# Rescheduling the sample-state update, its output and store, and the squares sum in the gated-delta state pass

A Trainium2 kernel in raw Bass, reviewed for correctness before it was run.

## The reference

~~~python
import math
import jax
import jax.numpy as jnp
from jax import lax
import numpy as np
D_MODEL = 1024
BATCH = 1
SEQ = 1024
DEPTH = 2
DEC_BATCH = 8
DEC_SEQ = 1
PAST_LEN = 4096
PAGE_SIZE = 128
N_AB = (DEPTH + 1) // 2
N_C = DEPTH // 2
SB_HEADS = 8
SB_HEAD_DIM = 64
SB_WIDTH = SB_HEADS * SB_HEAD_DIM
SB_BLOCK = 128
SB_LOGIT_BIAS_INIT = -8.0
GDN_HEADS = 4
GDN_DK = 128
GDN_DV = 128
GDN_WIDTH = GDN_HEADS * GDN_DV
GDN_CONV_DIM = GDN_HEADS * (2 * GDN_DK + GDN_DV)
CONV_W = 4
GDN_CHUNK = 64
AB_SIZES = (SB_WIDTH, SB_WIDTH, SB_WIDTH, SB_WIDTH, GDN_CONV_DIM, GDN_WIDTH, GDN_HEADS, GDN_HEADS)
AB_IN = 4 * SB_WIDTH + GDN_CONV_DIM + GDN_WIDTH + 2 * GDN_HEADS
AB_OUT = SB_WIDTH + GDN_WIDTH
RET_HEADS = 4
RET_DK = D_MODEL // RET_HEADS
RET_DV = 2 * D_MODEL // RET_HEADS
RET_WIDTH = RET_HEADS * RET_DV
RET_CHUNK = 128
ROPE_BASE = 10000.0
C_SIZES = (RET_HEADS * RET_DK, RET_HEADS * RET_DK, RET_WIDTH, RET_WIDTH)
C_IN = 2 * RET_HEADS * RET_DK + 2 * RET_WIDTH
MEM_LEN = 256
XA_HEADS = 4
XA_HEAD_DIM = D_MODEL // XA_HEADS
NORM_EPS = 1e-6
kernel_name = 'hybrid_stickbreak_gdn_retention_memxattn_step'
def rms_norm(x, g):
    xf = x.astype(jnp.float32)
    y = xf * lax.rsqrt(jnp.mean(xf * xf, axis=-1, keepdims=True) + NORM_EPS)
    return y.astype(x.dtype) * g
def l2_normalize(x):
    return x * lax.rsqrt(jnp.sum(x * x, axis=-1, keepdims=True) + NORM_EPS)
def split_last(x, sizes):
    return jnp.split(x, np.cumsum(sizes)[:-1].tolist(), axis=-1)
def to_chunks(a, c):
    b, t = a.shape[0], a.shape[1]
    a = a.reshape((b, t // c, c) + a.shape[2:])
    return jnp.moveaxis(a, (1, 2), (0, 3))
def from_chunks(a):
    n, b, h, c = a.shape[:4]
    return jnp.moveaxis(a, (0, 3), (1, 2)).reshape((b, n * c, h) + a.shape[4:])
def rotary(x, pos):
    half = x.shape[-1] // 2
    inv = ROPE_BASE ** (-jnp.arange(half, dtype=jnp.float32) / half)
    ang = pos.astype(jnp.float32)[:, None] * inv[None, :]
    cos = jnp.cos(ang)[None, :, None, :]
    sin = jnp.sin(ang)[None, :, None, :]
    x1, x2 = x[..., :half], x[..., half:]
    return jnp.concatenate([x1 * cos - x2 * sin, x2 * cos + x1 * sin], axis=-1)
def causal_conv(x_new, buf, w):
    xx = jnp.concatenate([buf.astype(x_new.dtype), x_new], axis=1)
    y = lax.conv_general_dilated(xx, w[:, None, :].astype(xx.dtype), window_strides=(1,), padding='VALID',
                                 dimension_numbers=('NWC', 'WIO', 'NWC'), feature_group_count=xx.shape[-1])
    return y, xx[:, xx.shape[1] - (CONV_W - 1):]
def stick_breaking_block(q, k, v, bias, q_pos, k_pos):
    z = (jnp.einsum('bqhd,bkhd->bhqk', q, k).astype(jnp.float32) * (SB_HEAD_DIM ** -0.5)
         + bias.astype(jnp.float32)[None, :, None, None])
    mask = k_pos[None, :] < q_pos[:, None]
    log_keep = jnp.where(mask, jax.nn.log_sigmoid(-z), 0.0)
    between = lax.cumsum(log_keep, axis=3, reverse=True) - log_keep
    a = jnp.where(mask, jnp.exp(jax.nn.log_sigmoid(z) + between), 0.0)
    return jnp.einsum('bhqk,bkhd->bqhd', a.astype(v.dtype), v)
def stick_breaking(q, k_all, v_all, bias, q_pos):
    b, t, h, d = q.shape
    k_pos = jnp.arange(k_all.shape[1])
    if t <= SB_BLOCK:
        return stick_breaking_block(q, k_all, v_all, bias, q_pos, k_pos)
    nb = t // SB_BLOCK
    qb = jnp.moveaxis(q.reshape(b, nb, SB_BLOCK, h, d), 1, 0)
    pb = q_pos.reshape(nb, SB_BLOCK)
    ob = lax.map(lambda xs: stick_breaking_block(xs[0], k_all, v_all, bias, xs[1], k_pos), (qb, pb))
    return jnp.moveaxis(ob, 0, 1).reshape(b, t, h, d)
def gated_delta_chunked(q, k, v, g, beta, s0, chunk):
    qc, kc, vc = to_chunks(q, chunk), to_chunks(k, chunk), to_chunks(v, chunk)
    gc = jnp.cumsum(to_chunks(g, chunk), axis=-1)
    bc = to_chunks(beta, chunk)
    tril = jnp.tril(jnp.ones((chunk, chunk), dtype=bool))
    stril = jnp.tril(jnp.ones((chunk, chunk), dtype=bool), -1)
    decay = jnp.exp(jnp.where(tril, gc[..., :, None] - gc[..., None, :], -jnp.inf))
    kb = kc * bc[..., None]
    eye = jnp.eye(chunk, dtype=jnp.float32)
    lower = eye + jnp.where(stril, jnp.einsum('nbhid,nbhjd->nbhij', kb, kc) * decay, 0.0)
    tmat = lax.linalg.triangular_solve(lower, jnp.broadcast_to(eye, lower.shape), left_side=True,
                                       lower=True, unit_diagonal=True)
    u = jnp.einsum('nbhij,nbhje->nbhie', tmat, vc * bc[..., None])
    w = jnp.einsum('nbhij,nbhjd->nbhid', tmat, kb * jnp.exp(gc)[..., None])
    def step(s, xs):
        qi, ki, ui, wi, gi, di = xs
        v_new = ui - jnp.einsum('bhcd,bhde->bhce', wi, s)
        attn = jnp.einsum('bhid,bhjd->bhij', qi, ki) * di
        o = (jnp.einsum('bhcd,bhde->bhce', qi * jnp.exp(gi)[..., None], s)
             + jnp.einsum('bhij,bhje->bhie', attn, v_new))
        g_last = gi[..., -1:]
        s = (s * jnp.exp(g_last)[..., None]
             + jnp.einsum('bhcd,bhce->bhde', ki * jnp.exp(g_last - gi)[..., None], v_new))
        return s, o
    s, o = lax.scan(step, s0, (qc, kc, u, w, gc, decay))
    return from_chunks(o), s
def retention_chunked(q, k, v, s0, chunk):
    h = q.shape[2]
    lg = jnp.log1p(-jnp.exp2(-5.0 - jnp.arange(h, dtype=jnp.float32)))
    idx = jnp.arange(chunk, dtype=jnp.float32)
    diff = idx[:, None] - idx[None, :]
    dmask = jnp.where(diff >= 0, jnp.exp(lg[:, None, None] * jnp.maximum(diff, 0.0)), 0.0)
    xi = jnp.exp(lg[:, None] * (idx + 1.0))[..., None]
    zeta = jnp.exp(lg[:, None] * (chunk - 1.0 - idx))[..., None]
    g_chunk = jnp.exp(lg * chunk)[:, None, None]
    qc, kc, vc = to_chunks(q, chunk), to_chunks(k, chunk), to_chunks(v, chunk)
    def step(s, xs):
        qi, ki, vi = xs
        inner = jnp.einsum('bhid,bhjd->bhij', qi, ki) * dmask
        o = jnp.einsum('bhij,bhje->bhie', inner, vi) + jnp.einsum('bhcd,bhde->bhce', qi * xi, s)
        s = g_chunk * s + jnp.einsum('bhcd,bhce->bhde', ki * zeta, vi)
        return s, o
    s, o = lax.scan(step, s0, (qc, kc, vc))
    return from_chunks(o), s
def mem_xattn(h, mk, mv, wq, wo):
    b, t, _ = h.shape
    q = (h @ wq).reshape(b, t, XA_HEADS, XA_HEAD_DIM)
    s = jnp.einsum('bthd,bmhd->bhtm', q, mk).astype(jnp.float32) * (XA_HEAD_DIM ** -0.5)
    p = jax.nn.softmax(s, axis=-1).astype(mv.dtype)
    o = jnp.einsum('bhtm,bmhd->bthd', p, mv).reshape(b, t, XA_HEADS * XA_HEAD_DIM)
    return o @ wo
def ab_mixer(h, pos, past_k, past_v, conv_buf, s0, w_in, sb_bias, conv_w, a_log, dt_bias, norm_g, w_out):
    b, t, _ = h.shape
    sb_q, sb_k, sb_v, sb_z, qkv, g_z, g_a, g_b = split_last(h @ w_in, AB_SIZES)
    shp = (b, t, SB_HEADS, SB_HEAD_DIM)
    k_rows, v_rows = sb_k.reshape(shp), sb_v.reshape(shp)
    k_all = jnp.concatenate([past_k.astype(k_rows.dtype), k_rows], axis=1)
    v_all = jnp.concatenate([past_v.astype(v_rows.dtype), v_rows], axis=1)
    o_sb = stick_breaking(sb_q.reshape(shp), k_all, v_all, sb_bias, pos).reshape(b, t, SB_WIDTH) * jax.nn.silu(sb_z)
    conv_out, conv_tail = causal_conv(qkv, conv_buf, conv_w)
    gq, gk, gv = jnp.split(jax.nn.silu(conv_out).astype(jnp.float32), [GDN_HEADS * GDN_DK, 2 * GDN_HEADS * GDN_DK], axis=-1)
    gq = l2_normalize(gq.reshape(b, t, GDN_HEADS, GDN_DK)) * (GDN_DK ** -0.5)
    gk = l2_normalize(gk.reshape(b, t, GDN_HEADS, GDN_DK))
    gv = gv.reshape(b, t, GDN_HEADS, GDN_DV)
    beta = jax.nn.sigmoid(g_b.astype(jnp.float32))
    g = -jnp.exp(a_log.astype(jnp.float32)) * jax.nn.softplus(g_a.astype(jnp.float32) + dt_bias.astype(jnp.float32))
    o_g, s_new = gated_delta_chunked(gq, gk, gv, g, beta, s0.astype(jnp.float32), min(GDN_CHUNK, t))
    o_g = rms_norm(o_g, norm_g.astype(jnp.float32)).reshape(b, t, GDN_WIDTH).astype(h.dtype) * jax.nn.silu(g_z)
    y = jnp.concatenate([o_sb, o_g], axis=-1) @ w_out
    return y, k_rows, v_rows, conv_tail, s_new.astype(s0.dtype)
def c_mixer(h, pos, s0, w_in, norm_g, w_out):
    b, t, _ = h.shape
    q, k, v, z = split_last(h @ w_in, C_SIZES)
    q = rotary(q.reshape(b, t, RET_HEADS, RET_DK).astype(jnp.float32), pos)
    k = rotary(k.reshape(b, t, RET_HEADS, RET_DK).astype(jnp.float32), pos) * (RET_DK ** -0.5)
    v = v.reshape(b, t, RET_HEADS, RET_DV).astype(jnp.float32)
    o, s_new = retention_chunked(q, k, v, s0.astype(jnp.float32), min(RET_CHUNK, t))
    o = rms_norm(o, norm_g.astype(jnp.float32)).reshape(b, t, RET_WIDTH).astype(h.dtype) * jax.nn.silu(z)
    return o @ w_out, s_new.astype(s0.dtype)
def trunk(x, sb_past_k, sb_past_v, conv_bufs, gdn_states, ret_states, mem_k, mem_v,
          norm_mix_g, norm_xa_g, w_in_ab, sb_logit_bias, conv_w_gdn, gdn_a_log, gdn_dt_bias, gdn_norm_g, w_out_ab,
          w_in_c, ret_norm_g, w_out_c, xa_wq, xa_wo, norm_final_g):
    pos = sb_past_k.shape[2] + jnp.arange(x.shape[1])
    ks, vs, convs, gdns, rets = [], [], [], [], []
    for layer in range(DEPTH):
        i = layer // 2
        h = rms_norm(x, norm_mix_g[layer])
        if layer % 2 == 0:
            y, k_rows, v_rows, conv_tail, s_gdn = ab_mixer(
                h, pos, sb_past_k[i], sb_past_v[i], conv_bufs[i], gdn_states[i], w_in_ab[i], sb_logit_bias[i],
                conv_w_gdn[i], gdn_a_log[i], gdn_dt_bias[i], gdn_norm_g[i], w_out_ab[i])
            ks.append(k_rows)
            vs.append(v_rows)
            convs.append(conv_tail)
            gdns.append(s_gdn)
        else:
            y, s_ret = c_mixer(h, pos, ret_states[i], w_in_c[i], ret_norm_g[i], w_out_c[i])
            rets.append(s_ret)
        x = x + y
        x = x + mem_xattn(rms_norm(x, norm_xa_g[layer]), mem_k[layer], mem_v[layer], xa_wq[layer], xa_wo[layer])
    return (rms_norm(x, norm_final_g), jnp.stack(ks), jnp.stack(vs), jnp.stack(gdns), jnp.stack(convs), jnp.stack(rets))
def setup_inputs(seed: int = 0) -> dict:
    key = jax.random.key(seed)
    keys = iter(jax.random.split(key, 40))
    f32 = jnp.float32
    n_pages = PAST_LEN // PAGE_SIZE
    n_phys = (DEC_BATCH * n_pages * 5) // 4
    def nrm(shape, scale):
        return jax.random.normal(next(keys), shape, f32) * scale
    inp = {}
    inp['x_prompt'] = nrm((BATCH, SEQ, D_MODEL), 1.0)
    inp['x_sample'] = nrm((DEC_BATCH, DEC_SEQ, D_MODEL), 1.0)
    inp['mem_prompt'] = nrm((BATCH, MEM_LEN, D_MODEL), 1.0)
    inp['cache_sb_k'] = nrm((N_AB, n_phys, PAGE_SIZE, SB_HEADS, SB_HEAD_DIM), 1.0)
    inp['cache_sb_v'] = nrm((N_AB, n_phys, PAGE_SIZE, SB_HEADS, SB_HEAD_DIM), 1.0)
    inp['state_gdn'] = nrm((N_AB, DEC_BATCH, GDN_HEADS, GDN_DK, GDN_DV), GDN_DK ** -0.5)
    inp['state_gdn_conv'] = nrm((N_AB, DEC_BATCH, CONV_W - 1, GDN_CONV_DIM), 1.0)
    inp['state_ret'] = nrm((N_C, DEC_BATCH, RET_HEADS, RET_DK, RET_DV), 0.5)
    inp['cache_mem_k'] = nrm((DEPTH, DEC_BATCH, MEM_LEN, XA_HEADS, XA_HEAD_DIM), 1.0)
    inp['cache_mem_v'] = nrm((DEPTH, DEC_BATCH, MEM_LEN, XA_HEADS, XA_HEAD_DIM), 1.0)
    perm = jax.random.permutation(next(keys), n_phys)
    inp['page_table'] = perm[:DEC_BATCH * n_pages].reshape(DEC_BATCH, n_pages).astype(jnp.int32)
    inp['norm_mix_g'] = 1.0 + nrm((DEPTH, D_MODEL), 0.02)
    inp['norm_xa_g'] = 1.0 + nrm((DEPTH, D_MODEL), 0.02)
    inp['w_in_ab'] = nrm((N_AB, D_MODEL, AB_IN), D_MODEL ** -0.5)
    inp['sb_logit_bias'] = SB_LOGIT_BIAS_INIT + nrm((N_AB, SB_HEADS), 0.25)
    inp['conv_w_gdn'] = nrm((N_AB, CONV_W, GDN_CONV_DIM), CONV_W ** -0.5)
    inp['gdn_a_log'] = jnp.log(jax.random.uniform(next(keys), (N_AB, GDN_HEADS), f32, 1.0, 16.0))
    dt = jnp.exp(jax.random.uniform(next(keys), (N_AB, GDN_HEADS), f32, math.log(1e-3), math.log(1e-1)))
    inp['gdn_dt_bias'] = dt + jnp.log(-jnp.expm1(-dt))
    inp['gdn_norm_g'] = 1.0 + nrm((N_AB, GDN_DV), 0.02)
    inp['w_out_ab'] = nrm((N_AB, AB_OUT, D_MODEL), AB_OUT ** -0.5)
    inp['w_in_c'] = nrm((N_C, D_MODEL, C_IN), D_MODEL ** -0.5)
    inp['ret_norm_g'] = 1.0 + nrm((N_C, RET_DV), 0.02)
    inp['w_out_c'] = nrm((N_C, RET_WIDTH, D_MODEL), RET_WIDTH ** -0.5)
    inp['xa_wq'] = nrm((DEPTH, D_MODEL, D_MODEL), D_MODEL ** -0.5)
    inp['xa_wk'] = nrm((DEPTH, D_MODEL, D_MODEL), D_MODEL ** -0.5)
    inp['xa_wv'] = nrm((DEPTH, D_MODEL, D_MODEL), D_MODEL ** -0.5)
    inp['xa_wo'] = nrm((DEPTH, D_MODEL, D_MODEL), D_MODEL ** -0.5)
    inp['norm_final_g'] = 1.0 + nrm((D_MODEL,), 0.02)
    return inp
def reference(x_prompt, x_sample, mem_prompt, cache_sb_k, cache_sb_v, state_gdn, state_gdn_conv, state_ret,
              cache_mem_k, cache_mem_v, page_table, norm_mix_g, norm_xa_g, w_in_ab, sb_logit_bias, conv_w_gdn,
              gdn_a_log, gdn_dt_bias, gdn_norm_g, w_out_ab, w_in_c, ret_norm_g, w_out_c, xa_wq, xa_wk, xa_wv,
              xa_wo, norm_final_g):
    bp, mlen = mem_prompt.shape[0], mem_prompt.shape[1]
    mem_k_prompt = jnp.einsum('bmd,lde->lbme', mem_prompt, xa_wk).reshape(DEPTH, bp, mlen, XA_HEADS, XA_HEAD_DIM)
    mem_v_prompt = jnp.einsum('bmd,lde->lbme', mem_prompt, xa_wv).reshape(DEPTH, bp, mlen, XA_HEADS, XA_HEAD_DIM)
    dt = x_prompt.dtype
    empty_kv = jnp.zeros((N_AB, bp, 0, SB_HEADS, SB_HEAD_DIM), dt)
    conv0 = jnp.zeros((N_AB, bp, CONV_W - 1, GDN_CONV_DIM), dt)
    gdn0 = jnp.zeros((N_AB, bp, GDN_HEADS, GDN_DK, GDN_DV), dt)
    ret0 = jnp.zeros((N_C, bp, RET_HEADS, RET_DK, RET_DV), dt)
    y_prompt, sb_k_prompt, sb_v_prompt, gdn_state_prompt, gdn_conv_prompt, ret_state_prompt = trunk(
        x_prompt, empty_kv, empty_kv, conv0, gdn0, ret0, mem_k_prompt, mem_v_prompt,
        norm_mix_g, norm_xa_g, w_in_ab, sb_logit_bias, conv_w_gdn, gdn_a_log, gdn_dt_bias, gdn_norm_g, w_out_ab,
        w_in_c, ret_norm_g, w_out_c, xa_wq, xa_wo, norm_final_g)
    n_seq, n_pages = page_table.shape
    past_k = cache_sb_k[:, page_table].reshape(N_AB, n_seq, n_pages * PAGE_SIZE, SB_HEADS, SB_HEAD_DIM)
    past_v = cache_sb_v[:, page_table].reshape(N_AB, n_seq, n_pages * PAGE_SIZE, SB_HEADS, SB_HEAD_DIM)
    y_sample, sb_k_sample, sb_v_sample, gdn_state_sample, gdn_conv_sample, ret_state_sample = trunk(
        x_sample, past_k, past_v, state_gdn_conv, state_gdn, state_ret, cache_mem_k, cache_mem_v,
        norm_mix_g, norm_xa_g, w_in_ab, sb_logit_bias, conv_w_gdn, gdn_a_log, gdn_dt_bias, gdn_norm_g, w_out_ab,
        w_in_c, ret_norm_g, w_out_c, xa_wq, xa_wo, norm_final_g)
    return (y_prompt, y_sample, sb_k_prompt, sb_v_prompt, gdn_state_prompt, gdn_conv_prompt, ret_state_prompt,
            mem_k_prompt, mem_v_prompt, sb_k_sample, sb_v_sample, gdn_state_sample, gdn_conv_sample, ret_state_sample)
_drawn_inputs = setup_inputs
def setup_inputs(seed=0):
    import zlib
    import numpy as np
    out = dict(_drawn_inputs(seed))
    spreads = {}
    factors = {'cache_sb_k': 5.942,
     'cache_sb_v': 4.908,
     'norm_xa_g': 8.0,
     'sb_logit_bias': 8.0,
     'gdn_norm_g': 5.293,
     'ret_norm_g': 6.082,
     'norm_final_g': 3.102}
    for name, (base, spread) in spreads.items():
        noise = np.random.default_rng([zlib.crc32(name.encode()), seed]).standard_normal(out[name].shape)
        drawn = base * np.exp(spread * noise) if base else spread * noise
        out[name] = jnp.asarray(drawn.astype(out[name].dtype))
    for name, factor in factors.items():
        out[name] = (out[name] * factor).astype(out[name].dtype)
    return out
~~~

## The kernel before

This version passed the check below.

Parts that the change does not touch are left out, as marked.

~~~python
import concourse.bass as bass
import numpy as np
from concourse import mybir
from contextlib import ExitStack
D = 1024
T = 1024
S = 8
NT = T + S
MEM = 256
PAST_PAGES = 32
PAGE = 128
N_PHYS = 320
SBH, SBD = 8, 64
GH = 4
XH, XD = 4, 256
RH = 4
KT = D // 128
NCH = 3
CH = NT // NCH
CHUNK = 128
NCK = T // CHUNK
EPS = 1e-6
CLIP = 40.0
GDN_SCALE = 128 ** -0.5
AB_Q, AB_K, AB_GATES, AB_V, AB_QKV = 0, 4, 8, 9, 13
AB_Z = 25
AB_GZ = 29
AB_TILES = 33
C_Q, C_K, C_V, C_PLAIN, C_Z, C_TILES = 0, 8, 16, 32, 32, 48
CONST = {}
# ... lines 31 to 36 left out
CONST_W = _at
# ... lines 38 to 68 left out
RETC_W = 128 + 128 + 3
# ... lines 70 to 82 left out
class Kit:
    used = ()
    def semaphore(self, name):
        s = self.nc.alloc_semaphore(name)
# ... lines 87 to 117 left out
def linear(k, w, w0, n_tiles, hi, lo, load=None, norm=None, fresh=None, funcs=(), out=None, resid=None, sumsq=False,
# ... lines 119 to 121 left out
    SLOTS = 4
    SUM_BANK = 3
    with ExitStack() as ctx:
        def sb(name, shape, dt=f32):
            return ctx.enter_context(nc.sbuf_tensor(k.name(name), shape, dt))
        def one(name):
            return k.semaphore(k.name(name))
# ... lines 129 to 346 left out
def final_norm(k, g, g_col, out):
    k.recycle()
    nc, ALU, f32, ps = k.nc, k.ALU, k.f32, k.ps
    SLOTS = 4
    with ExitStack() as ctx:
        def sb(name, shape):
            return ctx.enter_context(nc.sbuf_tensor(k.name(name), shape, f32))
        rstd = sb("rstd", [128, NT])
        y = sb("y", [128, SLOTS, NT])
        sum_done, log_done, r_done, y_done = (k.semaphore(k.name(n)) for n in ("sum_done", "log_done", "r_done", "y_done"))
        stored = [k.semaphore(k.name(f"stored{u}")) for u in range(SLOTS)]
# ... lines 358 to 382 left out
def load_split(k, src, src0, hi, lo, tokens):
    k.recycle()
    nc, ALU, f32 = k.nc, k.ALU, k.f32
    SLOTS = 4
    with ExitStack() as ctx:
        y = ctx.enter_context(nc.sbuf_tensor(k.name("in_raw"), [128, SLOTS, tokens], f32))
        loaded = [k.semaphore(k.name(f"loaded{u}")) for u in range(SLOTS)]
        hi_done = k.semaphore(k.name("hi_done"))
        lo_done = k.semaphore(k.name("lo_done"))
# ... lines 392 to 409 left out
SB_STEPS = [(u, c, i) for u in range(2) for c in range(2) for i in range(4 * c + 3, -1, -1)]
def sb_prompt(k, ab, og, bias, copies):
    k.recycle()
    nc, ALU, AF, f32, f32r, ps = k.nc, k.ALU, k.AF, k.f32, k.f32r, k.ps
    NS = len(SB_STEPS)
    PAIRS = SBH // 2
# ... lines 416 to 418 left out
    NZ = 6
    ZB, OB = 0, NZ
    PREP_1, PREP_0 = 2, 14
    TRANSPOSES = ((14, 0, OB + 1), (18, 1, OB))
    NA = NS - len(ends)
# ... lines 424 to 428 left out
    with ExitStack() as ctx:
        def sb(name, shape, dt=f32):
            return ctx.enter_context(nc.sbuf_tensor(k.name(name), shape, dt))
        def sem(name):
            return k.semaphore(k.name(name))
# ... lines 434 to 721 left out
W_PLAIN, W_SILU, W_MEM = 2, 1, 4
W_ORDER = (("plain", 0, 0), ("mem", 0, 1), ("plain", 1, 2), ("mem", 1, 0), ("silu", 0, 1), ("mem", 2, 2),
           ("mem", 3, 1))
def weave(k, early0, w_ab, hi, lo, ab, w_mem, m_hi, m_lo, mem_kv, og, cache_k, cache_v, page_table, bias):
    k.recycle(0)
    nc, ALU, AF, f32, f32r, ps = k.nc, k.ALU, k.AF, k.f32, k.f32r, k.ps
    NP, G = PAST_PAGES, 4
    NJ = NP // G
    W = NP * SBH
    SUF = 10
    NPOS = len(W_ORDER)
    A_BANK, M_BANK, SUMB, OB, CB = 0, 3, 5, 6, 7
    with ExitStack() as ctx:
        def sb(name, shape, dt=f32):
            return ctx.enter_context(nc.sbuf_tensor(k.name(name), shape, dt))
        def sem(name):
            return k.semaphore(k.name(name))
# ... lines 739 to 760 left out
        NE = AB_V - early0
# ... lines 762 to 766 left out
        RAW = [pos % 2 for pos in range(NPOS)]
        SLOT = [x[2] for x in W_ORDER]
        BANK = [M_BANK + n % 2 if kind == "mem" else A_BANK for kind, n, _ in W_ORDER]
# ... lines 770 to 920 left out
        def _(act):
# ... lines 922 to 937 left out
            def evacuate(s, first, pos):
                kind, n, _ = W_ORDER[pos]
                st = store_slot(kind, n)
                act.wait_ge(mm_done, NPOS * s + pos + 1)
                if first and pos == 0:
                    for e in range(3):
                        act.wait_ge(early_stored[e], 16 * len(range(e, NE, 3)))
                if kind == "mem":
                    if not first or n >= 2:
                        act.wait_ge(stored[st], 16 * (2 * s + n // 2))
                    act.copy(m_stage[:, n % 2, :], ps[:, M_BANK + n % 2, 0:MEM]).then_inc(evac_done, 1)
                    act.wait_ge(evac_done, NPOS * s + pos + 1)
                    act.dma_start(dram_tile(mem_kv, W_MEM * s + n), m_stage[:, n % 2, :]).then_inc(stored[st], 16)
                else:
                    if not first:
                        act.wait_ge(stored[st], 16 * s)
                    act.activation(stage[:, st, :].rearrange("p (c n) -> p c n", c=NCH), ps[:, A_BANK:A_BANK + 3, 0:CH],
                                   AF.Silu if kind == "silu" else AF.Copy).then_inc(evac_done, 1)
                    act.wait_ge(evac_done, NPOS * s + pos + 1)
                    t = AB_Z + s if kind == "silu" else AB_V + W_PLAIN * s + n
                    act.dma_start(dram_tile(ab, t), stage[:, st, :]).then_inc(stored[st], 16)
            for n in range(NE):
                act.wait_ge(early_mm, n + 1)
# ... lines 961 to 1058 left out
def gdn_front(k, ab, conv, conv_w, conv_buf, conv_s):
    k.recycle()
    nc, ALU, AF, f32, ps = k.nc, k.ALU, k.AF, k.f32, k.ps
    N, NQK, TAPS, GROUP = 3 * GH, 2 * GH, 4, 2
    OUTS = 4
    HALVES = T // 512
    with ExitStack() as ctx:
        def sb(name, shape):
            return ctx.enter_context(nc.sbuf_tensor(k.name(name), shape, f32))
        def sem(name):
            return k.semaphore(k.name(name))
# ... lines 1070 to 1081 left out
        silu_done, silu_v_done, silu_s_done, sq_done, ss_done, log_done, r_done, y_done, v_stored, tail_stored = (
            sem(n) for n in ("silu", "silu_v", "silu_s", "sq", "ss", "log", "r", "y", "v_st", "tail_st"))
        stored = [sem(f"st{u}") for u in range(OUTS)]
        block = ctx.enter_context(nc.Block())
        order = [g for pair in zip(range(NQK // GROUP), range(NQK // GROUP, N // GROUP)) for g in pair]
# ... lines 1087 to 1206 left out
def gdn(k, ab, conv, og, gains, a_log, dt_bias, state_in, state_p, state_s):
    nc, ALU, AF, f32, ps = k.nc, k.ALU, k.AF, k.f32, k.ps
    NG = NCK * GH
    NP = 2 * GH
    with ExitStack() as ctx:
        def sb(name, shape):
            return ctx.enter_context(nc.sbuf_tensor(k.name(name), shape, f32))
# ... lines 1214 to 1217 left out
        with nc.sbuf_tensor(k.name("gc_rows"), [128, NG, 128], f32) as gc_rows:
            gdn_gates(k, ab, a_log, dt_bias, beta, cols, gs, gc_rows)
            gdn_inverse(k, conv, beta, cols, gc_rows, w_all, u_all, attn_all, qe_all, kd_all)
        gdn_states(k, conv, og, gains, ab, cols, gs, state_in, state_p, state_s, w_all, u_all, attn_all, qe_all,
                   kd_all)
def gdn_gates(k, ab, a_log, dt_bias, beta, cols, gs, gc_rows):
    k.recycle()
    nc, ALU, AF, f32, ps = k.nc, k.ALU, k.AF, k.f32, k.ps
    NG, NTT = NCK * GH, NCK + 1
    with ExitStack() as ctx:
        def sb(name, shape):
            return ctx.enter_context(nc.sbuf_tensor(k.name(name), shape, f32))
        def sem(name):
            return k.semaphore(k.name(name))
# ... lines 1232 to 1337 left out
def gdn_inverse(k, conv, beta, cols, gc_rows, w_all, u_all, attn_all, qe_all, kd_all):
    k.recycle()
    nc, ALU, AF, f32, ps = k.nc, k.ALU, k.AF, k.f32, k.ps
    NP = 2 * GH
    LEVELS = 7
    with ExitStack() as ctx:
        def sb(name, shape):
            return ctx.enter_context(nc.sbuf_tensor(k.name(name), shape, f32))
        def sem(name):
            return k.semaphore(k.name(name))
# ... lines 1348 to 1445 left out
                            dve.wait_ge(tt_done, nth(LEVELS * i + n - 1, half))
                            dve.tensor_tensor(tt[:, j, :], tt[:, j, :], half_bank(2, half), ALU.subtract).then_inc(tt_done, 1)
                    if n == 0:
                        later()
            loop(dve, NCK // 2, body)
        @block.gpsimd
        def _(pool):
            def body(i, first):
                pool.wait_ge(col_done, 2 * i + 2)
                for n in range(LEVELS):
                    if n >= 2 or not first:
                        pool.wait_ge(m1_done, nth(LEVELS * i + n - 2, 1))
                    pool.tensor_tensor(bm[:, n % 2], mask(level[n]), bc(col[:, 3, :]), ALU.mult).then_inc(bm_done, 1)
            loop(pool, NCK // 2, body)
        @block.scalar
        def _(act):
            def body(i, first):
                span = bass.ds(NP * i, NP)
                act.wait_ge(clip_done, i + 1)
                act.activation(dec[:, :, :], dec[:, :, :], AF.Exp).then_inc(exp_done, 1)
                if not first:
                    act.wait_ge(qe_done, i)
                act.activation(er[:, :, :], gc_rows[:, span, :], AF.Exp).then_inc(er_done, 1)
                act.wait_ge(col_done, 2 * i + 2)
                act.wait_ge(vt_done, i + 1)
                for j in range(NP):
                    last = act.activation(vb[:, j, :], bank(3, j), AF.Copy, scale=col[:, 3, j:j + 1])
                last.then_inc(vb_done, 1)
                act.wait_ge(w_done, i + 1)
                act.copy(w_all[:, span, :], banks(3)).then_inc(wc_done, 1)
                act.wait_ge(u_done, i + 1)
                act.copy(u_all[:, span, :], banks(0)).then_inc(uc_done, 1)
            loop(act, NCK // 2, body)
        @block.tensor
        def _(pe):
            def eight(b, lhs, rhs, done, transpose=False):
                for j in range(NP):
                    if transpose:
                        last = pe.transpose(bank(b, j), lhs(j), k.c("ident"))
                    else:
                        last = pe.matmul(bank(b, j), lhs(j), rhs(j), start=True, stop=True)
                last.then_inc(done, 1)
            def four_of(half, b, lhs, rhs, done):
                for j in range(4 * half, 4 * half + 4):
                    last = pe.matmul(bank(b, j), lhs(j), rhs(j), start=True, stop=True)
                last.then_inc(done, 1)
            def body(i, first):
                of = lambda x: (lambda j: x[:, j, :])
                inp = lambda x: (lambda j: prob(x, j))
                eye = lambda j: k.c("ident")
                pe.wait_ge(loaded, 48 * (i + 1))
                if not first:
                    pe.wait_ge(uc_done, i)
                    pe.wait_ge(wc_done, i)
                eight(0, inp(kk), inp(kk), kk_done)
                eight(1, inp(kk), inp(q), qk_done)
                eight(2, inp(kk), None, kt_done, True)
                eight(3, inp(v), None, vt_done, True)
                pe.wait_ge(a0_done, i + 1)
                for n in range(LEVELS):
                    for half in range(2):
                        if n >= 1:
                            pe.wait_ge(t_done, nth((LEVELS - 1) * i + n - 1, half))
                        four_of(half, 0, of(a0), eye if n == 0 else of(t_), p1_done)
                    for half in range(2):
                        pe.wait_ge(m1_done, nth(LEVELS * i + n, half))
                        if n >= 1:
                            pe.wait_ge(tt_done, nth(LEVELS * i + n - 1, half))
                        if 1 <= n < LEVELS - 1:
                            if n == 1 and half == 0:
                                pe.wait_ge(attn_done, i + 1)
                            four_of(half, 1, of(tt), of(m1), p2_done)
                    if n == 0:
                        pe.wait_ge(kd_done, i + 1)
                        pe.wait_ge(kbe_done, i + 1)
                    for half in range(2):
                        four_of(half, 2, of(m1), eye if n == 0 else of(tt), p3_done)
                pe.wait_ge(tt_done, nth(LEVELS * i + LEVELS - 1, 1))
                pe.wait_ge(vb_done, i + 1)
                eight(3, of(kbe), of(tt), w_done)
                eight(0, of(tt), of(vb), u_done)
            loop(pe, NCK // 2, body)
def gdn_states(k, conv, og, gains, ab, cols, gs, state_in, state_p, state_s, w_all, u_all, attn_all, qe_all, kd_all):
    k.recycle()
    nc, ALU, AF, f32, ps = k.nc, k.ALU, k.AF, k.f32, k.ps
    assert NCK == 2 * GH
    with ExitStack() as ctx:
        def sb(name, shape):
            return ctx.enter_context(nc.sbuf_tensor(k.name(name), shape, f32))
        def sem(name):
            return k.semaphore(k.name(name))
        s = sb("state", [128, 2, GH, 128])
        se = sb("state_decayed", [128, GH, 128])
        vn = sb("v_new", [128, 2, GH, 128])
        gate = sb("gdn_gate", [128, GH, NT])
        sq, r, y, out = (sb(n, [128, 2, GH, 128]) for n in ("gn_sq", "gn_r", "gn_y", "gn_out"))
        st = sb("sample_states", [128, GH, S, 128])
        qkv = sb("sample_qkv", [128, 3 * GH, S])
        kb, vb = sb("sample_k_scaled", [128, GH, S]), sb("sample_v_scaled", [128, GH, S])
        s_done, ws_done, vn_done, ds_done, se_done, o_done, p_stored, gate_in = (
            sem(n) for n in ("s", "ws", "vn", "ds", "se", "o", "p_st", "gate_in"))
        sq_done, ss_done, log_done, r_done, y_done, out_done = (sem(n) for n in ("sq", "ss", "log", "r", "y", "out"))
        qkv_in, scaled_done, decayed, rows_done, st_done, so_done, st_stored = (
            sem(n) for n in ("qkv_in", "scaled", "decayed", "rows", "st", "so", "st_st"))
        st_in = [sem(f"st_in{h}") for h in range(GH)]
        out_stored = [sem("out_st0"), sem("out_st1")]
        samples_out = ps[:, 4, 0:GH * S].rearrange("p (h s) -> p h s", h=GH)
        def width(c):
            return CHUNK if c < NCK else S
        def chunk_out(c):
            return ps[:, 1 + c % 2, :].rearrange("p (h n) -> p h n", h=GH) if c < NCK else samples_out
        def sums(c):
            return ps[:, 7, 0:GH * width(c)].rearrange("p (h n) -> p h n", h=GH)
        block = ctx.enter_context(nc.Block())
        @block.sync
        def _(sp):
            def store_out(c):
                sp.wait_ge(out_done, c + 1)
                sp.dma_start(og[GH:2 * GH, :, CHUNK * c:CHUNK * c + width(c)].rearrange("t p n -> p t n"),
                             out[:, c % 2, :, 0:width(c)]).then_inc(out_stored[c % 2], 16)
            sp.dma_start(qkv[:, :, :], conv[:, :, T:NT].rearrange("t p n -> p t n")).then_inc(qkv_in, 16)
            sp.dma_start(st[:, 0], state_in[:, 0].rearrange("s p n -> p s n")).then_inc(st_in[0], 16)
            sp.dma_start(gate[:, :, :], ab[AB_GZ:AB_GZ + GH].rearrange("t p n -> p t n")).then_inc(gate_in, 16)
            for h in range(1, GH):
                sp.dma_start(st[:, h], state_in[:, h].rearrange("s p n -> p s n")).then_inc(st_in[h], 16)
            for c in range(NCK):
                if c >= 1:
                    store_out(c - 1)
                if c % 2:
                    sp.wait_ge(st_done, c // 2 + 1)
                    sp.dma_start(state_s[:, c // 2].rearrange("s p n -> p s n"), st[:, c // 2]).then_inc(st_stored, 16)
            sp.wait_ge(s_done, NCK + 1)
            sp.dma_start(state_p, s[:, NCK % 2]).then_inc(p_stored, 16)
            store_out(NCK - 1)
            store_out(NCK)
            sp.wait_ge(p_stored, 16)
            sp.wait_ge(st_stored, 16 * GH)
            sp.wait_ge(out_stored[0], 16 * (NCK // 2 + 1))
            sp.wait_ge(out_stored[1], 16 * (NCK // 2))
        @block.tensor
        def _(pe):
            def squares_sum(c):
                pe.wait_ge(sq_done, c + 1)
                if c >= 1:
                    pe.wait_ge(log_done, c)
                pe.matmul(sums(c), k.c("ones"), sq[:, c % 2, :, 0:width(c)], start=True, stop=True).then_inc(ss_done, 1)
            def new_values(h):
                if h == 0:
                    pe.wait_ge(scaled_done, 3)
                else:
                    pe.wait_ge(st_done, h)
                pe.wait_ge(st_in[h], 16)
                for n in range(S):
                    o = ps[:, 5 + n // 4, n % 4 * 128:n % 4 * 128 + 128]
                    pe.matmul(o, vb[:, h, n:n + 1].broadcast_to((128, 128)), k.c("ident"), start=True, stop=False)
                    last = pe.matmul(o, kb[:, h, n:n + 1].broadcast_to((128, 128)), st[:, h, n, :], start=False, stop=True)
                last.then_inc(rows_done, 1)
            def samples_output(h, half):
                pe.wait_ge(st_done, h + 1)
                for n in range(S // 2 * half, S // 2 * (half + 1)):
                    last = pe.matmul(ps[:, 4, S * h + n:S * h + n + 1], st[:, h, n, :], qkv[:, h, n:n + 1],
                                     start=True, stop=True)
                last.then_inc(so_done, 1)
            for c in range(NCK):
                h = c // 2
                pe.wait_ge(s_done, c + 1)
                for g in range(GH):
                    last = pe.matmul(ps[:, 0, 128 * g:128 * g + 128], w_all[:, GH * c + g, :], s[:, c % 2, g, :],
                                     start=True, stop=True)
                last.then_inc(ws_done, 1)
                if h >= 1:
                    samples_output(h - 1, c % 2)
                pe.wait_ge(vn_done, c + 1)
                for g in range(GH):
                    last = pe.matmul(ps[:, 3, 128 * g:128 * g + 128], kd_all[:, GH * c + g, :], vn[:, c % 2, g, :],
                                     start=True, stop=True)
                last.then_inc(ds_done, 1)
                if c >= 2:
                    pe.wait_ge(y_done, c - 1)
                for g in range(GH):
                    o = ps[:, 1 + c % 2, 128 * g:128 * g + 128]
                    pe.matmul(o, s[:, c % 2, g, :], qe_all[:, GH * c + g, :], start=True, stop=False)
                    last = pe.matmul(o, vn[:, c % 2, g, :], attn_all[:, GH * c + g, :], start=False, stop=True)
                last.then_inc(o_done, 1)
                if c >= 1:
                    squares_sum(c - 1)
                if c % 2 == 0:
                    new_values(h)
            for half in range(2):
                samples_output(GH - 1, half)
            squares_sum(NCK - 1)
            squares_sum(NCK)
        @block.vector
        def _(dve):
            def new_states(h):
                dve.wait_ge(rows_done, h + 1)
                dve.wait_ge(decayed, h + 1)
                for n in range(S):
                    last = dve.scalar_tensor_tensor(st[:, h, n, :], ps[:, 5 + n // 4, n % 4 * 128:n % 4 * 128 + 128],
                                                    qkv[:, GH + h, n:n + 1], st[:, h, n, :], ALU.mult, ALU.add)
                last.then_inc(st_done, 1)
            def normed(c):
                w = width(c)
                dve.wait_ge(r_done, c + 1)
                dve.tensor_tensor(y[:, c % 2, :, 0:w], chunk_out(c), r[:, c % 2, :, 0:w], ALU.mult).then_inc(y_done, 1)
                dve.wait_ge(y_done, c + 1)
                if c == 0:
                    dve.wait_ge(gate_in, 16)
                if c >= 2:
                    dve.wait_ge(out_stored[c % 2], 16 * (c // 2))
                dve.scalar_tensor_tensor(out[:, c % 2, :, 0:w], y[:, c % 2, :, 0:w], gains[:, G_GDN:G_GDN + 1],
                                         gate[:, :, CHUNK * c:CHUNK * c + w], ALU.mult, ALU.mult).then_inc(out_done, 1)
            dve.memset(s[:, 0], 0.0).then_inc(s_done, 1)
            dve.wait_ge(qkv_in, 16)
            by_head = [gs[:, a, :].rearrange("p (h s) -> p h s", h=GH) for a in range(2)]
            dve.tensor_tensor(vb[:, :, :], qkv[:, 2 * GH:3 * GH, :], by_head[1], ALU.mult).then_inc(scaled_done, 1)
            dve.scalar_tensor_tensor(kb[:, :, :], qkv[:, GH:2 * GH, :], -1.0, by_head[0], ALU.mult,
                                     ALU.mult).then_inc(scaled_done, 1)
            dve.wait_ge(scaled_done, 2)
            dve.tensor_tensor(kb[:, :, :], kb[:, :, :], by_head[1], ALU.mult).then_inc(scaled_done, 1)
            for c in range(NCK):
                dve.wait_ge(ws_done, c + 1)
                if c >= 2:
                    dve.wait_ge(o_done, c - 1)
                dve.tensor_tensor(vn[:, c % 2], u_all[:, GH * c:GH * c + GH, :],
                                  ps[:, 0, :].rearrange("p (h n) -> p h n", h=GH), ALU.subtract).then_inc(vn_done, 1)
                dve.wait_ge(ds_done, c + 1)
                dve.wait_ge(se_done, c + 1)
                if c >= 1:
                    dve.wait_ge(o_done, c)
                dve.tensor_tensor(s[:, (c + 1) % 2], se[:, :, :], ps[:, 3, :].rearrange("p (h n) -> p h n", h=GH),
                                  ALU.add).then_inc(s_done, 1)
                if c >= 1:
                    normed(c - 1)
                if c % 2:
                    new_states(c // 2)
            normed(NCK - 1)
            normed(NCK)
        @block.gpsimd
        def _(pool):
            for c in range(NCK):
                pool.wait_ge(s_done, c + 1)
                pool.tensor_tensor(se[:, :, :], s[:, c % 2],
                                   cols[:, 3, GH * c:GH * c + GH, None].broadcast_to((128, GH, 128)),
                                   ALU.mult).then_inc(se_done, 1)
                if c % 2 == 0:
                    h = c // 2
                    pool.wait_ge(rows_done, h + 1)
                    pool.tensor_tensor(st[:, h], st[:, h], gs[:, 0, S * h:S * h + S, None].broadcast_to((128, S, 128)),
                                       ALU.mult).then_inc(decayed, 1)
        @block.scalar
        def _(act):
            def squares(c):
                act.wait_ge(*((o_done, c + 1) if c < NCK else (so_done, 2 * GH)))
                if c >= 2:
                    act.wait_ge(ss_done, c - 1)
                act.activation(sq[:, c % 2, :, 0:width(c)], chunk_out(c), AF.Square).then_inc(sq_done, 1)
            def inverse_root(c):
                rr = r[:, c % 2, :, 0:width(c)]
                act.wait_ge(ss_done, c + 1)
                if c >= 2:
                    act.wait_ge(y_done, c - 1)
                act.activation(rr, sums(c), AF.Ln, bias=k.c("eps"), scale=1.0 / 128).then_inc(log_done, 1)
                act.wait_ge(log_done, c + 1)
                act.activation(rr, rr, AF.Exp, scale=-0.5).then_inc(r_done, 1)
            act.preload_act_table_set("natural_log_exp_and_others")
            for c in range(NCK):
                squares(c)
                if c >= 1:
                    inverse_root(c - 1)
            squares(NCK)
            inverse_root(NCK - 1)
            inverse_root(NCK)
def cross_attend(k, xq, kv, kv0, mem_k, mem_v, s0, og):
    k.recycle()
    nc, ALU, AF, f32, ps = k.nc, k.ALU, k.AF, k.f32, k.ps
    NB = 4
    BT = NB * 128
    PER = T // BT
    NBATCH = XH * PER
    MB = MEM // 128
    NR = S * XH
    NKV = 4
    SCALE = XD ** -0.5
    HALF = D // 2
    MID = NBATCH // 2
    PV_SLOTS = [(MID, 2)] + [(n, j) for n in range(MID + 1, NBATCH) for j in range(3)]
    assert len(PV_SLOTS) >= S and 2 * MID == S
    with ExitStack() as ctx:
        def sb(name, shape):
            return ctx.enter_context(nc.sbuf_tensor(k.name(name), shape, f32))
        def sem(name):
            return k.semaphore(k.name(name))
        q = sb("xa_q", [128, 2, 2, T])
        kk, vt = sb("xa_k", [128, 2, 2, MEM]), sb("xa_vt", [128, 2, 2, MEM])
        v = sb("xa_v", [128, MB, XD])
        p = sb("xa_p", [128, 2, NB, MEM])
        pt = sb("xa_pt", [128, MB, BT])
        mx, nmx, sm, rs = (sb(n, [128, 2, NB]) for n in ("xa_mx", "xa_nmx", "xa_sum", "xa_rs"))
        o = sb("xa_o", [128, 2, 2, BT])
        head_in, stored = ([sem(f"{n}{u}") for u in range(2)] for n in ("head_in", "stored"))
        (vt_done, v_done, s_done, mx_done, nmx_done, e_done, rs_done, p_done, t_done, pt_done, o_done, oc_done) = (
            sem(n) for n in ("vt", "v", "s", "mx", "nmx", "e", "rs", "p", "t", "pt", "o", "oc"))
        qs = sb("xs_q", [128, KT, S])
        cached = sb("xs_kv", [128, NKV, MB, D])
        prod = sb("xs_prod", [128, MB, D])
        z = sb("xs_z", [128, MB, NR])
        zt = sb("xs_zt", [NR, MEM])
        smx, snmx, ssm, srs = (sb(n, [NR, 1]) for n in ("xs_mx", "xs_nmx", "xs_sum", "xs_rs"))
        spt = sb("xs_pt", [128, MB, S, NR + XH])
        om = sb("xs_masked", [2 * NR, HALF])
        so = sb("xs_o", [128, KT, S])
        cached_in = [sem(f"cached{j}") for j in range(NKV)]
        (q_in, rows_done, dot_done, zt_done, smx_done, snmx_done, se_done, srs_done, sp_done, st_done, spt_done,
         pv_done, om_done, col_done, so_done, so_stored, zeroed) = (
            sem(n) for n in ("q_in", "rows", "dot", "zt", "smx", "snmx", "se", "srs", "sp", "st", "spt", "pv", "om",
                             "col", "so", "so_st", "zeroed"))
        block = ctx.enter_context(nc.Block())
        @block.sync
        def _(sp):
            def head(h):
                u = h % 2
                if h >= 2:
                    sp.wait_ge(s_done, PER * (h - 1))
                    sp.wait_ge(vt_done, h - 1)
                for dst, src in ((q, xq[2 * h:2 * h + 2, :, 0:T]), (kk, kv[kv0 + 2 * h:kv0 + 2 * h + 2]),
                                 (vt, kv[kv0 + 8 + 2 * h:kv0 + 8 + 2 * h + 2])):
                    sp.dma_start(dst[:, u], src.rearrange("t p n -> p t n")).then_inc(head_in[u], 16)
            def cache(i):
                if i >= S + NKV:
                    sp.wait_ge(pv_done, i - S - NKV + 1)
                elif i >= NKV:
                    sp.wait_ge(dot_done, i - NKV + 1)
                src = mem_k[s0 + i] if i < S else mem_v[s0 + i - S]
                sp.dma_start(cached[:, i % NKV], src.rearrange("(b p) n -> p b n", p=128)).then_inc(cached_in[i % NKV], 16)
            def store(n):
                sp.wait_ge(oc_done, n + 1)
                sp.dma_start(og[2 * (n // PER):2 * (n // PER) + 2, :, BT * (n % PER):BT * (n % PER) + BT]
                             .rearrange("t p n -> p t n"), o[:, n % 2]).then_inc(stored[n % 2], 16)
            head(0)
            sp.dma_start(qs[:, :, :], xq[:, :, T:NT].rearrange("t p n -> p t n")).then_inc(q_in, 16)
            cache(0)
            cache(1)
            head(1)
            cache(2)
            cache(3)
            for n in range(NBATCH):
                if n >= 1:
                    store(n - 1)
                if n % PER == 0 and 2 <= n // PER + 1 < XH:
                    head(n // PER + 1)
                for j in range(2):
                    if NKV + 2 * n + j < 2 * S:
                        cache(NKV + 2 * n + j)
            store(NBATCH - 1)
            sp.wait_ge(so_done, 1)
            sp.dma_start(og[0:KT, :, T:NT].rearrange("t p n -> p t n"), so[:, :, :]).then_inc(so_stored, 16)
            sp.wait_ge(so_stored, 16)
            for u in range(2):
                sp.wait_ge(stored[u], 16 * (NBATCH // 2))
        @block.tensor
        def _(pe):
            def scores(n):
                h = n // PER
                if n % PER == 0:
                    pe.wait_ge(head_in[h % 2], 48 * (h // 2 + 1))
# ... lines 1812 to 1861 left out
            def sample_weights_out():
                pe.wait_ge(sp_done, 1)
                for m in range(MB):
                    last = pe.transpose(ps[:, 7, NR * m:NR * m + NR], zt[:, 128 * m:128 * m + 128],
                                        k.c("ident")[0:NR, 0:NR])
                last.then_inc(st_done, 1)
            def weighted(s):
                pe.wait_ge(cached_in[(S + s) % NKV], 16 * ((S + s) // NKV + 1))
# ... lines 1870 to 1964 left out
        def _(act):
# ... lines 1966 to 1978 left out
            def beside(n, j):
# ... lines 1980 to 1983 left out
                if n == MID and j == 1:
                    act.wait_ge(st_done, 1)
                    act.wait_ge(zeroed, 1)
                    act.copy(spt[:, :, :, 0:XH], ps[:, 7, 0:MB * NR].rearrange("p (m s h) -> p m s h", m=MB, s=S)
# ... lines 1988 to 2005 left out
def rotary_tiles(k, ctx):
    def sb(name):
        return ctx.enter_context(k.nc.sbuf_tensor(k.name(name), [128, 2, NT], k.f32))
    return sb("rope"), sb("rot_x"), sb("rot_t"), sb("ret_q"), sb("ret_k")
def rotate(k, pool, cc, h, cs, x, t, q, kk, before=None):
    ALU = k.ALU
    x_in, parts, done = (k.semaphore(k.name(n)) for n in ("rot_in", "rot_products", "rotated"))
# ... lines 2013 to 2028 left out
def first_rotation(k, pool, stored, cc, rope, tiles):
# ... lines 2030 to 2032 left out
    table = k.semaphore(k.name("table"))
# ... lines 2034 to 2036 left out
def retention(k, cc, og, gains, ret_const, state_in, state_p, state_s, tiles):
    nc, f32 = k.nc, k.f32
    cs, x, t, *first = tiles
    with ExitStack() as ctx:
        qk = [first, [ctx.enter_context(nc.sbuf_tensor(k.name(n), [128, 2, NT], f32)) for n in ("ret_q", "ret_k")]]
        for h in range(RH):
            retention_head(k, cc, h, ret_const, *qk[h % 2], og, gains, state_in, state_p, state_s,
                           (cs, x, t, *qk[(h + 1) % 2]) if h + 1 < RH else None)
def retention_head(k, cc, h, ret_const, q, kk, og, gains, state_in, state_p, state_s, rotation):
    k.recycle()
    nc, ALU, AF, f32, ps = k.nc, k.ALU, k.AF, k.f32, k.ps
    NSL = 4
    NV = 4
    DV = 4
    assert NCK == S
    with ExitStack() as ctx:
        def sb(name, shape):
            return ctx.enter_context(nc.sbuf_tensor(k.name(name), shape, f32))
        def sem(name):
            return k.semaphore(k.name(name))
# ... lines 2057 to 2077 left out
        SO = 128
        SS = 256
# ... lines 2080 to 2086 left out
        def _(sp):
# ... lines 2088 to 2096 left out
            def store_state(n):
                sp.wait_ge(new_done, 2 * n + 2)
                sp.dma_start(state_s[n, h].rearrange("t p n -> p t n"), new[:, n % 2]).then_inc(new_stored[n % 2], 16)
            def store_out(c):
                sp.wait_ge(out_done, c + 1)
# ... lines 2102 to 2132 left out
        def _(pe):
# ... lines 2134 to 2147 left out
            def prepare(c):
# ... lines 2149 to 2168 left out
                last.then_inc(vt_done, 1)
            def squares_sum(c):
                pe.wait_ge(sq_done, c + 1)
                if c >= 1:
# ... lines 2173 to 2181 left out
            for c in range(NCK):
# ... lines 2183 to 2190 left out
                if c >= 1:
                    squares_sum(c - 1)
                pe.wait_ge(in_done, c + 1)
                pe.wait_ge(qx_done, c + 1)
# ... lines 2195 to 2207 left out
            sample_out(S - 1)
            squares_sum(NCK - 1)
            squares_sum(NCK)
        @block.vector
        def _(dve):
# ... lines 2213 to 2311 left out
INPUTS = ["x_t", "mem_t", "consts", "sb_mask", "rope", "ret_const", "w_ab", "w_oab", "w_c", "w_oc", "w_xq", "w_xo",
          "w_mem", "gains", "conv_w", "sb_bias", "a_log", "dt_bias", "page_table", "cache_k", "cache_v", "gdn_state",
          "gdn_conv", "ret_state", "mem_k", "mem_v"]
OUTPUTS = {
# ... lines 2316 to 2321 left out
G_MIX, G_XA, G_FINAL, G_GDN, G_RET, G_W = 0, 16, 32, 40, 41, 45
def trunk_program(nc, ins, outs, upto=99):
# ... lines 2324 to 2332 left out
    with ExitStack() as ctx:
        def scratch(n, shape):
            return nc.dram_tensor(n, shape, f32, kind="Internal").ap()
# ... lines 2336 to 2340 left out
        k.ps = ctx.enter_context(nc.psum_tensor("ps", [128, 8, 512], f32))
        consts = ctx.enter_context(nc.sbuf_tensor("consts_sb", [128, CONST_W], f32))
        sb_mask = ctx.enter_context(nc.sbuf_tensor("sb_mask_sb", [128, 128], f32))
        gains = ctx.enter_context(nc.sbuf_tensor("gains_sb", [128, G_W], f32))
        k.sb_mask = sb_mask
        k.c = lambda n: consts[:, CONST[n][0]:CONST[n][1]]
        def halves(tokens):
            hi = nc.sbuf_tensor(name("in_hi"), [128, KT, tokens], k.f32r)
            lo = nc.sbuf_tensor(name("in_lo"), [128, KT, tokens], k.f32r)
            return hi, lo
        AF = k.AF
        (a, b), (c, d) = halves(NT), halves(MEM)
        with a as hi, b as lo, c as m_hi, d as m_lo:
            with nc.sbuf_tensor("layer0_in", [128, KT, NT], f32) as x, nc.sbuf_tensor("layer0_sumsq", [128, NT], f32) as sumsq:
# ... lines 2355 to 2361 left out
        x = ctx.enter_context(nc.sbuf_tensor("residual", [128, KT, NT], f32))
        k.x, k.sumsq = x, ctx.enter_context(nc.sbuf_tensor("sumsq", [128, NT], f32))
# ... lines 2364 to 2416 left out
def kernel(**inputs):
# ... lines 2418 to 2421 left out
    ins = {n: nc.dram_tensor(f"in_{n}", arrays[n].shape, mybir.dt.from_np(arrays[n].dtype), kind="ExternalInput").ap()
           for n in INPUTS}
    outs = {n: nc.dram_tensor(f"out_{n}", shape, mybir.dt.float32, kind="ExternalOutput").ap()
# ... lines 2425 to 2481 left out
~~~

## The change

The change spreads the sample-state work of `gdn_states` more evenly over the eight chunk trips. Each head's update on the vector engine is split into two halves of four samples, one at the end of the odd trip and one in the next even trip, right after `vn` (for the last head, after the loop). The pool engine's decay moves to the odd trip, and the store of a head's states moves two trips later. The tensor engine issues the previous chunk's `squares_sum` straight after the `w_all` product, so that it fills the wait for `vn_done`.

~~~diff
--- before.py
+++ after.py
@@ -1562,19 +1562,22 @@
             def store_out(c):
                 sp.wait_ge(out_done, c + 1)
                 sp.dma_start(og[GH:2 * GH, :, CHUNK * c:CHUNK * c + width(c)].rearrange("t p n -> p t n"),
                              out[:, c % 2, :, 0:width(c)]).then_inc(out_stored[c % 2], 16)
+            def store_states(h):
+                sp.wait_ge(st_done, 2 * h + 2)
+                sp.dma_start(state_s[:, h].rearrange("s p n -> p s n"), st[:, h]).then_inc(st_stored, 16)
             sp.dma_start(qkv[:, :, :], conv[:, :, T:NT].rearrange("t p n -> p t n")).then_inc(qkv_in, 16)
             sp.dma_start(st[:, 0], state_in[:, 0].rearrange("s p n -> p s n")).then_inc(st_in[0], 16)
             sp.dma_start(gate[:, :, :], ab[AB_GZ:AB_GZ + GH].rearrange("t p n -> p t n")).then_inc(gate_in, 16)
             for h in range(1, GH):
                 sp.dma_start(st[:, h], state_in[:, h].rearrange("s p n -> p s n")).then_inc(st_in[h], 16)
             for c in range(NCK):
                 if c >= 1:
                     store_out(c - 1)
-                if c % 2:
-                    sp.wait_ge(st_done, c // 2 + 1)
-                    sp.dma_start(state_s[:, c // 2].rearrange("s p n -> p s n"), st[:, c // 2]).then_inc(st_stored, 16)
+                if c % 2 and c > 1:
+                    store_states(c // 2 - 1)
+            store_states(GH - 1)
             sp.wait_ge(s_done, NCK + 1)
             sp.dma_start(state_p, s[:, NCK % 2]).then_inc(p_stored, 16)
             store_out(NCK - 1)
             store_out(NCK)
@@ -1592,17 +1595,17 @@
             def new_values(h):
                 if h == 0:
                     pe.wait_ge(scaled_done, 3)
                 else:
-                    pe.wait_ge(st_done, h)
+                    pe.wait_ge(st_done, 2 * h)
                 pe.wait_ge(st_in[h], 16)
                 for n in range(S):
                     o = ps[:, 5 + n // 4, n % 4 * 128:n % 4 * 128 + 128]
                     pe.matmul(o, vb[:, h, n:n + 1].broadcast_to((128, 128)), k.c("ident"), start=True, stop=False)
                     last = pe.matmul(o, kb[:, h, n:n + 1].broadcast_to((128, 128)), st[:, h, n, :], start=False, stop=True)
                 last.then_inc(rows_done, 1)
             def samples_output(h, half):
-                pe.wait_ge(st_done, h + 1)
+                pe.wait_ge(st_done, 2 * h + half + 1)
                 for n in range(S // 2 * half, S // 2 * (half + 1)):
                     last = pe.matmul(ps[:, 4, S * h + n:S * h + n + 1], st[:, h, n, :], qkv[:, h, n:n + 1],
                                      start=True, stop=True)
                 last.then_inc(so_done, 1)
@@ -1612,8 +1615,10 @@
                 for g in range(GH):
                     last = pe.matmul(ps[:, 0, 128 * g:128 * g + 128], w_all[:, GH * c + g, :], s[:, c % 2, g, :],
                                      start=True, stop=True)
                 last.then_inc(ws_done, 1)
+                if c >= 1:
+                    squares_sum(c - 1)
                 if h >= 1:
                     samples_output(h - 1, c % 2)
                 pe.wait_ge(vn_done, c + 1)
                 for g in range(GH):
@@ -1626,22 +1631,20 @@
                     o = ps[:, 1 + c % 2, 128 * g:128 * g + 128]
                     pe.matmul(o, s[:, c % 2, g, :], qe_all[:, GH * c + g, :], start=True, stop=False)
                     last = pe.matmul(o, vn[:, c % 2, g, :], attn_all[:, GH * c + g, :], start=False, stop=True)
                 last.then_inc(o_done, 1)
-                if c >= 1:
-                    squares_sum(c - 1)
                 if c % 2 == 0:
                     new_values(h)
             for half in range(2):
                 samples_output(GH - 1, half)
             squares_sum(NCK - 1)
             squares_sum(NCK)
         @block.vector
         def _(dve):
-            def new_states(h):
+            def new_states(h, half):
                 dve.wait_ge(rows_done, h + 1)
                 dve.wait_ge(decayed, h + 1)
-                for n in range(S):
+                for n in range(S // 2 * half, S // 2 * (half + 1)):
                     last = dve.scalar_tensor_tensor(st[:, h, n, :], ps[:, 5 + n // 4, n % 4 * 128:n % 4 * 128 + 128],
                                                     qkv[:, GH + h, n:n + 1], st[:, h, n, :], ALU.mult, ALU.add)
                 last.then_inc(st_done, 1)
             def normed(c):
@@ -1668,8 +1671,10 @@
                 if c >= 2:
                     dve.wait_ge(o_done, c - 1)
                 dve.tensor_tensor(vn[:, c % 2], u_all[:, GH * c:GH * c + GH, :],
                                   ps[:, 0, :].rearrange("p (h n) -> p h n", h=GH), ALU.subtract).then_inc(vn_done, 1)
+                if c % 2 == 0 and c > 0:
+                    new_states(c // 2 - 1, 1)
                 dve.wait_ge(ds_done, c + 1)
                 dve.wait_ge(se_done, c + 1)
                 if c >= 1:
                     dve.wait_ge(o_done, c)
@@ -1677,9 +1682,10 @@
                                   ALU.add).then_inc(s_done, 1)
                 if c >= 1:
                     normed(c - 1)
                 if c % 2:
-                    new_states(c // 2)
+                    new_states(c // 2, 0)
+            new_states(GH - 1, 1)
             normed(NCK - 1)
             normed(NCK)
         @block.gpsimd
         def _(pool):
@@ -1687,9 +1693,9 @@
                 pool.wait_ge(s_done, c + 1)
                 pool.tensor_tensor(se[:, :, :], s[:, c % 2],
                                    cols[:, 3, GH * c:GH * c + GH, None].broadcast_to((128, GH, 128)),
                                    ALU.mult).then_inc(se_done, 1)
-                if c % 2 == 0:
+                if c % 2:
                     h = c // 2
                     pool.wait_ge(rows_done, h + 1)
                     pool.tensor_tensor(st[:, h], st[:, h], gs[:, 0, S * h:S * h + S, None].broadcast_to((128, S, 128)),
                                        ALU.mult).then_inc(decayed, 1)
~~~

## The check

The check is the build for the chip, then a run in the instruction-level simulator with its race detector on. The run must end, and the outputs must be finite and agree with the reference within bounds. The ways it can end:

A. it passes
B. a data race: two accesses to the same memory (SBUF, PSUM or DRAM) that nothing orders, a PSUM bank conflict among them
C. a semaphore race: a wait that different increments can meet, or an increment or clear that is not ordered with a wait and can change what the wait sees
D. deadlock or hang: instructions wait on each other for ever, whether the build finds the cycle, the simulator stops, or the run times out
E. NaN or inf turns up in an output or on the way
F. wrong values: finite, but they differ from the reference by more than the check allows
G. a read of memory that was never written or still holds another tile's data, or an access out of bounds
H. the build refuses the kernel: no space, an operand or instruction that the hardware rules do not allow, or a check of the builder such as low-precision accumulation
I. the chip stops the program with an error

## The review, before the run

The risk lies in `st_done`, which now counts halves, and in the new order of work inside each trip.

**`st_done` counts.** The vector engine calls `new_states(c // 2, 0)` in trips 1, 3, 5, 7. It calls `new_states(c // 2 - 1, 1)` in trips 2, 4, 6, and `new_states(GH - 1, 1)` after the loop. The order is (0,0), (0,1), (1,0) and so on to (3,1), so half (h, x) brings the count to 2h+x+1, ending at 8. One in-order engine makes every increment.
- `samples_output` waits for `2 * h + half + 1`, which is exactly its half. Samples 0–3 and 4–7 are disjoint bytes of `st`, so reading half 0 while half 1 is being written is safe.
- `new_values` waits for `2 * h`, meaning both halves of head h-1.
- `store_states` waits for `2 * h + 2`, meaning both halves of h.

**Banks 5 and 6.** The tensor engine writes them only in `new_values`. For h ≥ 1 that follows every vector read of head h-1, and afterwards nothing writes them until the next `new_values`. The Trainium skill's PSUM page says overlapping accesses by two engines to one bank and quadrant collide; no pair here can overlap.

**`st[:, h]`.** The chain is load, PE read (`st_in[h]`), pool decay (`rows_done >= h + 1`), vector update (`decayed >= h + 1`), then PE output and DMA store. The decay covers all eight samples before either half begins.

**Deadlock, by trip.**
- In even trip c = 2h, PE waits for `st_done >= 2h-1`, from vector trip c-1. After `o_done` it waits for 2h, which the vector engine makes after `vn(c)` and before its `ds_done` wait.
- That half needs `rows_done >= h` from PE trip c-2 and `decayed >= h` from pool trip c-1. Neither needs later work.
- In odd trip c = 2h+1, PE waits for `st_done >= 2h`, from vector trip c-1. The pool's `rows_done >= h+1` comes from PE trip c-1.
- At the end, `st_done` reaches 8 before `normed(7)`, with no need of SP. PE outputs (3,0) and (3,1) follow, and `so_done` totals 6+2 = 8, as `squares(8)` requires.

**Moved `squares_sum(c-1)`.** It needs `sq_done >= c`, made from `o_done` of trip c-1, and `log_done >= c-1`. The latter is `inverse_root(c-2)`, whose `ss_done >= c-1` was made in PE trip c-1. ACT therefore never needs the present trip's output first.
- Bank 7 is rewritten only after ACT's `Ln` read.
- `sq` is reused only after `ss_done >= c - 1`.
- `r` is reused only after `y_done`.

**SP order.** Stores of heads 0, 1, 2 fall in trips 3, 5, 7, waiting for 2, 4, 6, which come from vector trips 2, 4, 6. Head 3 follows the loop. There are four stores, matching `16 * GH`. `normed(5)` needs the output stores of chunks 1 and 3; the latter follows `store_states(0)`, whose wait is already met by vector trip 2. There is no cycle.

**Unchanged double buffers.** `vn` is reused after `o_done >= c-1`. `s` is reused after `o_done >= c` and `se_done`. `se` is rewritten after `s_done`. Banks 1 and 2 are rewritten after `y_done >= c-1`.

**Other checks.** Index ranges are 0–3 and 4–7, since `S // 2 * half` parses as (S//2)*half. Every sample is updated once, with the same arithmetic, so values do not change. No tile or bank is added, and no new operand form appears.

The least trusted place is the even trip, where `new_values(h)` waits for the second half of head h-1 made in the same trip. It closes because `new_states(c // 2 - 1, 1)` stands before the vector engine's `ds_done` and `o_done` waits and depends only on earlier trips.

Chances: A 95%, B 1.5%, C 0.5%, D 1.5%, E 0.3%, F 0.7%, G 0.3%, H 0.1%, I 0.1%.

Forecast: A

## The result

The version passed the check.

## Which parts matter

Each of these was run through the same check:

- the change without its part at lines 1574 to 1596 (from `if c % 2:`) of the kernel before: failed with a data race ("RaceCondition: Single-core race (core 0) / READ(sample_states_316) without proper synchronization with prior op WRITE(sample_states_316) which is DVE instruction #1025, but this READ is only synchronized with DVE instructions through #1023. The current op is SDMA packets on HWDGE queue of SP (qSPDynamicHW) engines 0,1,2,3,4,5,6,7,8,9,10,11,12,13,14,15 (#439 on engine 0). / Prior Instruction I-11022 : DVE TensorScalarPtr wait:S[decayed_336]>=1 out=[dt.float32@sample_states_316_set+512:[[4096, 128], [1, 128]]] in=[dt.float32@ps_set+3072:[[4096, 128], [1, 1")
- the change without its part at lines 1604 to 1616 (from `pe.wait_ge(st_done, h + 1)`) of the kernel before: deadlocked ("DeadlockException: Deadlock detected! / simulate(): machine quiescent with 51 timeline(s) still parked — deadlock: /   core 0 I-10666: parked on SemWait { wait: SyncWait { sync_type: semaphore, id: 170, ant_name: Some("out_333"), wait_mode: sem_ge_imm, wait_value: Some(1), wait_reg: None }, receive_overhead_ns: 0 }")

## Why

The change holds because `st_done` is renumbered from one increment per head to two, and every waiter of it is renumbered to match. By the code, no engine waits for work that itself needs that engine's later work.

**`st_done` counts.** The vector engine alone increments it, in the order (0,0), (0,1), (1,0) up to (3,1), so half (h, x) brings it to 2h+x+1. The waits follow: `2 * h + half + 1` in `samples_output`, `2 * h` in `new_values`, and `2 * h + 2` in `store_states`.

**The store.** One run decides this place. Without the part at lines 1574 to 1596, SP keeps `sp.wait_ge(st_done, c // 2 + 1)` in trip 1 and stores head 0 at a count of 1, when only samples 0–3 are new. The tool reports a DMA read from SP's queue against a write at `sample_states_316_set+512`. Each sample takes 128 elements, so 512 is sample 4 of head 0. The source `ps_set+3072` is bank 6 at column 0, again sample 4. The unordered write is therefore the first instruction of `new_states(0, 1)`.

Leaving that part out also restores `pe.wait_ge(st_done, h)` in `new_values`. By the code, the tensor engine could then rewrite banks 5 and 6 while the second half still reads bank 6. The report concerns the store, so that wait alone is not run.

**The moved squares sum.** The part at lines 1604 to 1616 holds both the new wait in `samples_output` and the insertion of `squares_sum(c - 1)` after `ws_done`. Without it the old call is still deleted, so inside the loop no `squares_sum` is left. The chain in code order is as follows.
- ACT trip 1 does `squares(1)`, then `inverse_root(0)` waits for `ss_done >= 1`.
- The vector engine in trip 1 reaches `normed(0)` and waits for `r_done >= 1`. Its `new_states(0, 0)` stands after that.
- The tensor engine in trip 2 reaches `samples_output(0, 0)`, which waits for `st_done >= 1`. The first remaining `squares_sum` stands after its loop.
- SP trip 1 sits in `store_out(0)`, waiting for `out_done >= 1`. This is the parked wait that the message prints; the other three are read from the code.

The failure thus shows that the sum must be issued within the loop. It does not test the wait `2 * h + half + 1` by itself. With the old `h + 1`, `samples_output(0, 1)` would still be ordered, because `new_values(1)` before it waits for a count of 2. But `samples_output(1, 0)` could start at a count of 2, while samples 0–3 of head 1 are finished only at 3; that is not run.

In its new place the sum needs `sq_done >= c`, which follows `o_done` of trip c-1, and `log_done >= c-1`, which follows the squares sum of trip c-1. Both are earlier work.

**The second half in the even trip.** `new_values(h)` in tensor trip 2h waits for `st_done >= 2 * h`. The vector engine makes that count in its trip 2h, after `vn`. If the half had been put after `vn` of trip 2h+1, the vector engine would first wait there for `ws_done`, which the tensor engine issues only after `new_values(h)`. That would be a deadlock; it is not run.

**The decay.** The pool scales all eight samples of a head behind `rows_done >= h + 1`, and both halves wait for `decayed >= h + 1`. Its shift to odd trips was not run alone, and neither run shows whether that shift is needed.

The evidence does not settle whether the new schedule is faster, since no timing is shown.

## On a chip

The pass leaves open whether the schedule gains any time on a chip; nothing shown measures it. For PSUM, the Trainium skill's page "PSUM — Partial Sum Buffer" says two engines meeting on one bank and quadrant give an error status and wrong data. For banks 5 and 6 the code keeps them apart through `rows_done` and `st_done`, but no chip run is shown.

## The review in hindsight

The forecast of A was right. The deciding step was "half (h, x) brings the count to 2h+x+1", checked against each of the three waiters. The run that kept the old store failed at the place this count protects, with the write at sample 4 of head 0.

The review's check of the moved `squares_sum` also stands. It showed that both waits look back to trip c-1.

One sentence is loose: "At the end, `st_done` reaches 8 before `normed(7)`, with no need of SP." The last halves stand behind `normed(6)` in vector trip 7, which waits for `out_stored[0]` to reach 48, and SP makes that with the stores of chunks 0, 2 and 4. This is harmless. `store_out(4)` is in SP trip 5, and the only state store before it is `store_states(0)`, whose count of 2 comes from vector trip 2.

The reason given for the least trusted place is also narrower than it sounds. Standing before the `ds_done` wait is sufficient there, but what matters is that the half comes before the vector engine's `ws_done` wait of the next trip.

## What to carry to other kernels

When one increment is split into two, write down the count after each increment and check every waiter of that semaphore, DMA stores included: here one store left on the old count became a race on the second half's bytes. When a call is moved within a loop, make sure that it stands in exactly one place and that its waits look only to earlier work; with the old call deleted and the new one missing, the run deadlocked.
